# A change to a kernel

A Trainium2 kernel in Tile. Each change is traced through the code before it is run; then its result is given, and at the end why.

## The inputs

From the reference program:

~~~python
D_MODEL = 1024
BATCH = 1
SEQ = 1024
DEPTH = 1
HEAD_DIM = 64
DSA_HEADS = 8
DSA_WIDTH = DSA_HEADS * HEAD_DIM
IDX_HEADS = 8
IDX_DIM = 32
TOPK_MAX = 256
DIFF_HEADS = 4
DIFF_DIM = 64
DIFF_VDIM = 2 * DIFF_DIM
DIFF_QK_WIDTH = DIFF_HEADS * 2 * DIFF_DIM
DIFF_WIDTH = DIFF_HEADS * DIFF_VDIM
DIFF_SUBLN_EPS = 1e-5
N_BRANCH = 2
ROPE_THETA = 500000.0
ROT_FRACTION = 4
ROT_DIM_HEAD = HEAD_DIM // ROT_FRACTION
ROT_DIM_IDX = IDX_DIM // ROT_FRACTION
Q_BLOCK = 128
FFN_MULT = 256
D_FF = -(-8 * D_MODEL // (3 * FFN_MULT)) * FFN_MULT
NORM_EPS = 1e-6
IN_SPLITS = (
    DSA_WIDTH,
    DSA_WIDTH,
    DSA_WIDTH,
    IDX_HEADS * IDX_DIM,
    IDX_DIM,
    IDX_HEADS,
    DIFF_QK_WIDTH,
    DIFF_QK_WIDTH,
    DIFF_WIDTH,
    N_BRANCH * D_MODEL,
)
D_IN = sum(IN_SPLITS)
kernel_name = 'hybrid_dsa_diffattn_gated_block'
_drawn_inputs = setup_inputs
def setup_inputs(seed: int = 0) -> dict:
    key = jax.random.key(seed)
    ks = jax.random.split(key, 20)
    f32 = jnp.float32
    def normal(k, shape, std):
        return jax.random.normal(k, shape, dtype=f32) * std
    def gain(k, shape):
        return 1.0 + normal(k, shape, 0.02)
    return {
        'x': normal(ks[0], (BATCH, SEQ, D_MODEL), 1.0),
        'positions': jnp.broadcast_to(jnp.arange(SEQ, dtype=jnp.int32), (BATCH, SEQ)),
        'norm_mix_g': gain(ks[1], (DEPTH, D_MODEL)),
        'w_in': normal(ks[2], (DEPTH, D_MODEL, D_IN), D_MODEL ** -0.5),
        'idx_k_norm_g': gain(ks[3], (DEPTH, IDX_DIM)),
        'idx_k_norm_b': normal(ks[4], (DEPTH, IDX_DIM), 0.02),
        'diff_lambda_q1': normal(ks[5], (DEPTH, DIFF_DIM), 0.1),
        'diff_lambda_k1': normal(ks[6], (DEPTH, DIFF_DIM), 0.1),
        'diff_lambda_q2': normal(ks[7], (DEPTH, DIFF_DIM), 0.1),
        'diff_lambda_k2': normal(ks[8], (DEPTH, DIFF_DIM), 0.1),
        'diff_subln_g': gain(ks[9], (DEPTH, DIFF_VDIM)),
        'gate_b': normal(ks[10], (DEPTH, N_BRANCH * D_MODEL), 0.02),
        'w_branch_dsa': normal(ks[11], (DEPTH, DSA_WIDTH, D_MODEL), DSA_WIDTH ** -0.5),
        'w_branch_diff': normal(ks[12], (DEPTH, DIFF_WIDTH, D_MODEL), DIFF_WIDTH ** -0.5),
        'w_out': normal(ks[13], (DEPTH, D_MODEL, D_MODEL), D_MODEL ** -0.5),
        'norm_ffn_g': gain(ks[14], (DEPTH, D_MODEL)),
        'w_ffn_in': normal(ks[15], (DEPTH, D_MODEL, 2 * D_FF), D_MODEL ** -0.5),
        'w_ffn_out': normal(ks[16], (DEPTH, D_FF, D_MODEL), D_FF ** -0.5),
        'norm_final_g': gain(ks[17], (D_MODEL,)),
    }
def setup_inputs(seed=0):
    import zlib
    import numpy as np
    out = dict(_drawn_inputs(seed))
    spreads = {}
    factors = {'norm_mix_g': 2.824,
     'idx_k_norm_g': 8.0,
     'idx_k_norm_b': 8.0,
     'diff_lambda_q1': 8.0,
     'diff_lambda_k2': 3.304,
     'diff_subln_g': 5.651,
     'gate_b': 8.0,
     'norm_ffn_g': 4.165,
     'norm_final_g': 2.872}
    for name, (base, spread) in spreads.items():
        noise = np.random.default_rng([zlib.crc32(name.encode()), seed]).standard_normal(out[name].shape)
        drawn = base * np.exp(spread * noise) if base else spread * noise
        out[name] = __import__('jax').numpy.asarray(drawn.astype(out[name].dtype))
    for name, factor in factors.items():
        out[name] = (out[name] * factor).astype(out[name].dtype)
    return out
~~~

## The kernel

This version passes the check below. Parts that the changes do not touch are left out, as marked.

~~~python
import math
from contextlib import ExitStack
import concourse.bass as bass
import concourse.tile as tile
from concourse import mybir
from concourse._compat import with_exitstack
F32 = mybir.dt.float32
F32R = mybir.dt.float32r
BF = mybir.dt.bfloat16
I32 = mybir.dt.int32
AF = mybir.ActivationFunctionType
OP = mybir.AluOpType
AX = mybir.AxisListType
PSUM = bass.MemoryType.PSUM
DRAM = bass.MemoryType.DRAM
P = 128
S = 1024
D = 1024
NT = S // P
KC = D // P
F = 2816
NF = F // P
N_TOP = 256
DROP = 2
LAM_INIT = 0.8 - 0.6 * math.exp(-0.3 * 0)
EPS = 1e-6
SUB_EPS = 1e-5
BIG = 1e30
FILL = -3.4028235e38
GONE = -3.3e38
FREQ = [1.0, 0.1939227432012558, 0.03760603070259094, 0.007292664609849453,
        0.0014142135623842478, 0.00027424818836152554, 5.3182957344688475e-05,
        1.0313385246263351e-05]
def _pi_parts():
    v, parts = 2.0 * math.pi, []
    for _ in range(4):
        e = math.floor(math.log2(v)) - 7
        p = math.floor(v / 2.0 ** e) * 2.0 ** e
        parts.append(p)
        v -= p
    return parts
@with_exitstack
def block_kernel(ctx, tc, x, pos, g_mix, w_qk, w_v, q_scale, w_idx, w_gate, ikg, ikb, lams, sub_g, gate_b,
                 w_bdsa, w_bdiff, w_out, g_ffn, w_ffi, w_ffo, g_fin, out):
    nc = tc.nc
    V, A, G, T = nc.vector, nc.scalar, nc.gpsimd, nc.tensor
    const = ctx.enter_context(tc.tile_pool(name="const", bufs=1))
    dram = ctx.enter_context(tc.tile_pool(name="scratch", bufs=1, space=DRAM))
    ps = ctx.enter_context(tc.tile_pool(name="ps", bufs=2, space=PSUM))
    small = ctx.enter_context(tc.tile_pool(name="small", bufs=10))
    def mm_bank():
        return ps.tile([P, 512], F32, name="mm")
    def tr_bank():
        return ps.tile([P, 4, P], F32, name="tr")
    def big_bank():
        return ps.tile([P, 2, 512], F32, name="big")
    ident = const.tile([P, P], F32, name="ident")
    caus = const.tile([P, P], F32, name="caus")
    zero = const.tile([P, P], F32, name="zero")
    G.memset(zero, 0.0)
    G.memset(ident, 1.0)
    G.affine_select(ident, ident, pattern=[[-1, P]], compare_op=OP.is_equal, fill=0.0, base=0,
                    channel_multiplier=1)
    G.affine_select(caus, zero, pattern=[[-1, P]], compare_op=OP.is_ge, fill=BIG, base=0,
                    channel_multiplier=1)
    def column(src, n, name):
        t = const.tile([P, n], F32, name=name)
        nc.sync.dma_start(t, src)
        return t
    def row(src, n, name, pool=const):
        t = pool.tile([P, n], F32, name=name, bufs=1)
        nc.sync.dma_start(t, bass.AP(tensor=src.tensor, offset=src.offset, ap=[[0, P], [1, n]]))
        return t
    nhalf = const.tile([P, NT], F32, name="nhalf")
    G.memset(nhalf, -0.5)
    def rsqrt(dst, ssq, n, eps):
        k = ssq.shape[-1]
        v = small.tile([P, NT], F32, name="rs_v")
        V.tensor_scalar(v[:, :k], ssq, 1.0 / n, eps, op0=OP.mult, op1=OP.add)
        G.tensor_tensor(dst, v[:, :k], nhalf[:, :k], op=OP.pow)
    def split(hi, lo, src, lo_eng):
        A.activation(hi, src, AF.Copy)
        lo_eng.tensor_sub(lo, src, hi.bitcast(F32))
    qk_hi = [dram.tile([64, 16, S], F32, name=f"qkh{g}") for g in range(2)]
    qk_lo = [dram.tile([64, 16, S], F32, name=f"qkl{g}") for g in range(2)]
    v_dr = [dram.tile([NT, P, 512], F32, name=f"vdr{g}") for g in range(2)]
    gate_dr = [dram.tile([P, S], F32, name=f"gdr{c}") for c in range(16)]
    mb_dr = [dram.tile([P, S], F32, name=f"mbdr{c}") for c in range(KC)]
    PASS = ((0, 0), (1, 0), (0, 1))
    class Weights:
        def __init__(self, pool, raw, n, tag=""):
            self.pool, self.raw, self.n, self.tag = pool, raw, n, tag
        def get(self, src, lo_eng=G, tag="", n=None):
            w = src.shape[-1]
            raw = self.pool.tile([P, 1024], F32, name="raw", bufs=self.raw)
            nc.sync.dma_start(raw[:, :w], src)
            hi = self.pool.tile([P, 1024], F32R, name="whi" + tag, bufs=n or self.n)
            lo = self.pool.tile([P, 1024], F32R, name="wlo" + tag, bufs=n or self.n)
            split(hi[:, :w], lo[:, :w], raw[:, :w], lo_eng)
            return hi, lo
    def norm(pool, xt, grow, **kw):
        h = pool.tile([P, D], F32, **(kw or {"name": "h"}))
        sq = small.tile([P, 1], F32, name="ssq")
        A.activation(h, xt, AF.Square, accum_out=sq)
        r = small.tile([P, 1], F32, name="rstd")
        rsqrt(r, sq, D, EPS)
        V.scalar_tensor_tensor(h, xt, r, grow, op0=OP.mult, op1=OP.mult)
        return h
    def to_T(h, hi, lo):
        for q in range(2):
            pt = tr_bank()
            for j in range(4):
                k = q * 4 + j
                T.transpose(pt[:, j, :], h[:, k * P:(k + 1) * P], ident)
            split(hi[:, q * 4:q * 4 + 4, :], lo[:, q * 4:q * 4 + 4, :], pt, V)
    def halves(i):
        ext = (i + 1) * P
        return (1, ext) if ext <= 512 else (2, ext // 2)
    ph = ExitStack()
    bs = ExitStack()
    bp = bs.enter_context(tc.tile_pool(name="bias", bufs=1, side="right"))
    bias = [bp.tile([P, (i + 1) * P], BF, name=f"bias{i}") for i in range(NT)]
# ... lines 123 to 126 left out
    hp = ph.enter_context(tc.tile_pool(name="hT", bufs=1))
    hT = [hp.tile([P, KC, S], F32R, name="hT_hi"), hp.tile([P, KC, S], F32R, name="hT_lo")]
    kst_p = ph.enter_context(tc.tile_pool(name="work", bufs=1))
    work = {i: kst_p.tile([P, (i + 1) * P], F32, name=f"score{i}") for i in range(2, NT)}
    wp1 = ph.enter_context(tc.tile_pool(name="w1", bufs=1))
    W = Weights(wp1, 2, 4)
    def rope(eng, pool, xv, tabs, half, **kw):
        x1, x2 = xv[..., 0:half], xv[..., half:2 * half]
        shp = list(x1.shape)
        a = pool.tile([shp[0], 2] + shp[1:], F32, name="rope_a", **kw)
        b = pool.tile([shp[0], 2] + shp[1:], F32, name="rope_b", **kw)
        eng.tensor_mul(a[:, 0], x1, tabs[0])
        eng.tensor_mul(a[:, 1], x2, tabs[1])
        eng.tensor_mul(b[:, 0], x2, tabs[2])
        eng.tensor_mul(b[:, 1], x1, tabs[3])
        eng.tensor_add(x1, a[:, 0], b[:, 0])
        eng.tensor_add(x2, a[:, 1], b[:, 1])
    late = ExitStack()
    ip = late.enter_context(tc.tile_pool(name="idx", bufs=2))
    kst = ip.tile([P, S], F32R, name="kst", bufs=1)
    IX = ip.tile([P, NT, 296], F32, name="ix", bufs=1)
    def idx_proj(t):
        pt = mm_bank()
        n = 0
        for k in range(KC):
            for a, b in PASS:
                T.matmul(pt[:, :296], lhsT=hT[a][:, k, t * P:(t + 1) * P],
                         rhs=wi[k // 2][b][:, (k % 2) * 296:(k % 2) * 296 + 296],
                         start=n == 0, stop=n == 23)
                n += 1
        A.activation(IX[:, t, :], pt[:, :296], AF.Copy)
    def idx_keys(rp):
        kx = IX[:, :, 256:288]
        bc = [P, NT, 32]
        mu = small.tile([P, NT], F32, name="mu")
        V.tensor_reduce(mu, kx, axis=AX.X, op=OP.add)
        V.tensor_scalar(mu, mu, 1.0 / 32, None, op0=OP.mult)
        V.tensor_sub(kx, kx, mu[:, :, None].to_broadcast(bc))
        kj = sp.tile([P, 512], F32, name="xx", bufs=4)[:, :256].rearrange("p (t d) -> p t d", t=NT)
        V.tensor_mul(kj, kx, kx)
        kvar = small.tile([P, NT], F32, name="kvar")
        V.tensor_reduce(kvar, kj, axis=AX.X, op=OP.add)
        kr = small.tile([P, NT], F32, name="krs")
        rsqrt(kr, kvar, 32, EPS)
        V.tensor_mul(kx, kx, kr[:, :, None].to_broadcast(bc))
        V.tensor_mul(kx, kx, kg[:, None, :].to_broadcast(bc))
        V.tensor_add(kx, kx, kb[:, None, :].to_broadcast(bc))
        tabs = [tb[:, :, j:j + 1, :].to_broadcast([P, NT, 9, 4]) for tb in (csI, snI) for j in range(2)]
        rope(V, rp, IX[:, :, 0:288].rearrange("p t (m d) -> p t m d", d=32), tabs, 4)
        V.tensor_scalar(IX[:, :, 288:296], IX[:, :, 288:296], 1.0 / 16, None, op0=OP.mult)
        V.tensor_scalar(IX[:, DROP, 288:296], IX[:, DROP, 288:296], -1.0, None, op0=OP.mult)
    def idx_kT(g):
        k4 = ip.tile([P, 4, 4, 32], F32, name="q4", bufs=1)
        A.activation(k4, IX[:, 4 * g:4 * g + 4, None, 256:288].to_broadcast([P, 4, 4, 32]), AF.Copy)
        tr = tr_bank()
        for j in range(4):
            T.transpose(tr[:, j, :], k4[:, j].rearrange("p a b -> p (a b)"), ident)
        ksl = kst[:, g * 512:(g + 1) * 512]
        tf = tr.rearrange("p a b -> p (a b)")
        A.activation(ksl, tf, AF.Copy)
        for q0 in (32, 96):
            V.tensor_sub(ksl[q0:q0 + 32], tf[q0:q0 + 32], ksl[q0:q0 + 32].bitcast(F32))
    ready = {"t": 1}
    def idx_q(t, g, qst):
        q4 = ip.tile([P, 4, 4, 32], F32, name="q4", bufs=1)
        A.activation(q4, IX[:, t, g * P:(g + 1) * P].rearrange("p (h d) -> p h d", h=4)
                     [:, :, None, :].to_broadcast([P, 4, 4, 32]), AF.Copy)
        tr = tr_bank()
        for j in range(4):
            T.transpose(tr[:, j, :], q4[:, j].rearrange("p a b -> p (a b)"), ident)
        A.activation(qst[:, 4 * g:4 * g + 4, :], tr, AF.Copy)
        V.tensor_sub(qst[64:128, 4 * g:4 * g + 4, :], tr[64:128],
                     qst[64:128, 4 * g:4 * g + 4, :].bitcast(F32))
    def logits_gen():
        nq = None
        for t in range(2, NT):
            ext = (t + 1) * P
            ix = IX[:, t, :]
            if nq is None:
                nq = ip.tile([P, 8, P], F32R, name="qst")
# ... lines 207 to 210 left out
            for h in range(8):
# ... lines 212 to 215 left out
                rl = ip.tile([P, S], F32, name="rl")
# ... lines 217 to 225 left out
                if h in (3, 5) and t + 1 < NT:
                    if h == 3:
                        nq = ip.tile([P, 8, P], F32R, name="qst")
# ... lines 229 to 238 left out
    def topk_gen():
        for t in range(2, NT):
# ... lines 241 to 243 left out
            for _ in range((ext - N_TOP if t == DROP else N_TOP) // 8):
                m8 = small.tile([P, 8], F32, name="m8")
# ... lines 246 to 255 left out
    def pump(us, lg):
        debt["us"] += us
        for _ in range(lg):
            c = next(lg_it, None)
            if c is None:
                break
            debt["us"] -= c
        while debt["us"] > 0:
            c = next(tk_it, None)
            if c is None:
                debt["us"] = 0.0
                break
            debt["us"] -= c
    with tc.tile_pool(name="xin", bufs=2) as xp:
        xts = {}
        def load_x(i):
            xts[i] = xp.tile([P, D], F32, name="xt")
            nc.sync.dma_start(xts[i], x[i * P:(i + 1) * P, :])
        load_x(0)
        grow = row(g_mix, D, "grow", xp)
        load_x(1)
        hs = {0: norm(xp, xts[0], grow)}
        wi = [W.get(w_idx[j], V if j % 2 else G) for j in range(4)]
        for i in range(NT + 1):
            if i + 2 < NT:
# ... lines 281 to 283 left out
            if i < NT:
                to_T(hs.pop(i), hT[0][:, :, i * P:(i + 1) * P], hT[1][:, :, i * P:(i + 1) * P])
            if 0 <= i - 1 < NT:
                idx_proj(i - 1)
        posi = const.tile([P, NT], I32, name="posi")
        nc.sync.dma_start(posi, pos)
        gb = column(gate_b, 16, "gb")
        sg = column(sub_g, 1, "sg")
        V.tensor_scalar(sg, sg, 1.0 - LAM_INIT, None, op0=OP.mult)
        qs = column(q_scale, 1, "qs")
        kg = row(ikg, 32, "kg")
        kb = row(ikb, 32, "kb")
        lam_t = row(lams, 256, "lam_t")
    posf = const.tile([P, NT], F32, name="posf")
    V.tensor_copy(posf, posi)
    sp = late.enter_context(tc.tile_pool(name="stage", bufs=2))
    tabT = [sp.tile([P, S], F32, name=f"tab{j}", bufs=1) for j in range(2)]
    csI = const.tile([P, NT, 2, 4], F32, name="csI")
    snI = const.tile([P, NT, 2, 4], F32, name="snI")
    MAGIC = 1.5 * 2.0 ** 23
    with tc.tile_pool(name="rope", bufs=1, side="right") as rp:
        ang = rp.tile([P, NT, 8], F32, name="ang")
        kk = rp.tile([P, NT, 8], F32, name="kk")
        kh = rp.tile([P, NT, 8], F32, name="kh")
        sn = rp.tile([P, NT, 8], F32, name="sn")
        cs = rp.tile([P, NT, 8], F32, name="cs")
        for f in range(8):
            V.tensor_scalar(ang[:, :, f], posf, FREQ[f], None, op0=OP.mult)
        V.tensor_scalar(kk, ang, 1.0 / (2.0 * math.pi), None, op0=OP.mult)
        V.tensor_scalar(kk, kk, MAGIC, None, op0=OP.add)
        V.tensor_scalar(kk, kk, -MAGIC, None, op0=OP.add)
# ... lines 315 to 317 left out
        for c in _pi_parts():
            V.scalar_tensor_tensor(ang, kh, -c, ang, op0=OP.mult, op1=OP.add)
            V.scalar_tensor_tensor(ang, kk, -c, ang, op0=OP.mult, op1=OP.add)
        V.tensor_scalar(ang, ang, 3.1415925, -3.1415925, op0=OP.min, op1=OP.max)
        A.activation(sn, ang, AF.Sin)
        A.activation(cs, ang, AF.Abs)
        V.tensor_scalar(cs, cs, -1.0, math.pi / 2, op0=OP.mult, op1=OP.add)
        A.activation(cs, cs, AF.Sin)
        for j in range(2):
            V.tensor_copy(csI[:, :, j, :], cs[:, :, 0:8:2])
            V.tensor_scalar(snI[:, :, j, :], sn[:, :, 0:8:2], 2.0 * j - 1.0, None, op0=OP.mult)
        for j, src in enumerate((cs, sn)):
            for g in range(2):
                wide = sp.tile([P, 512], F32, name="xx", bufs=4).rearrange("p (t a b) -> p t a b", t=4, a=8)
                V.tensor_copy(wide, src[:, 4 * g:4 * g + 4, :, None].to_broadcast([P, 4, 8, 16]))
                tr = tr_bank()
                for i in range(4):
                    T.transpose(tr[:, i, :], wide[:, i].rearrange("p a b -> p (a b)"), ident)
                A.activation(tabT[j][:, g * 512:(g + 1) * 512], tr.rearrange("p a b -> p (a b)"), AF.Copy)
        idx_keys(rp)
    nlam = const.tile([P, 1], F32, name="nlam")
    lsc = const.tile([P, 2, 64], F32, name="lsc")
    lsm = const.tile([P, 2], F32, name="lsm")
    lv = lam_t.rearrange("p (a b c) -> p a b c", a=2, b=2)
    V.tensor_mul(lsc, lv[:, :, 0, :], lv[:, :, 1, :])
    V.tensor_reduce(lsm, lsc, axis=AX.X, op=OP.add)
    A.activation(lsm, lsm, AF.Exp)
    V.tensor_sub(nlam, lsm[:, 1:2], lsm[:, 0:1])
    V.tensor_scalar(nlam, nlam, -LAM_INIT, None, op0=OP.add)
    srcs = []
    for br in range(2):
        srcs += [w_qk[br, c] for c in range(8)]
    srcs += [w_v[g, j] for g in range(4) for j in range(2)] + [w_gate[c] for c in range(16)]
    wt = {}
    def fetch(n):
        if n < len(srcs) and n not in wt:
            wt[n] = W.get(srcs[n])
    def chunk_mm(dst, w, u):
        n = 0
        for k in range(KC):
            for a, b in PASS:
                T.matmul(dst, lhsT=w[b][:, k * P:(k + 1) * P], rhs=hT[a][:, k, u * 512:(u + 1) * 512],
                         start=n == 0, stop=n == 23)
                n += 1
    def store(br, c, u, hi, lo):
        for t, dr in ((hi, qk_hi), (lo, qk_lo)):
            nc.sync.dma_start(dr[br].rearrange("d m s -> (d m) s")[c * P:(c + 1) * P, u * 512:(u + 1) * 512],
                              t.bitcast(F32))
    def st_tiles():
        return sp.tile([P, 512], F32R, name="st_hi", bufs=3), sp.tile([P, 512], F32R, name="st_lo", bufs=3)
    fetch(0)
    fetch(1)
    extra = [lambda: idx_kT(0), lambda: idx_kT(1)]
    def fill(us):
        if extra:
            extra.pop(0)()
        else:
            pump(us, 2)
    roped = []
    FC = 1
    def flush():
        while roped:
            b_, u_, outs = roped.pop()
            for c_, o in enumerate(outs):
                hi, lo = st_tiles()
                split(hi, lo, o, V)
                store(b_, c_, u_, hi, lo)
    for br in range(2):
        w0 = 8 * br
        for u in range(2):
            fetch(w0 + 2 + u)
            xx = []
            for c in range(2):
                pt = mm_bank()
                chunk_mm(pt, wt[w0 + c], u)
                xx.append(sp.tile([P, 512], F32, name="xx", bufs=4))
# ... lines 394 to 398 left out
            ra = sp.tile([P, 512], F32, name="ra", bufs=1)
            rb = sp.tile([P, 512], F32, name="rb", bufs=1)
# ... lines 401 to 407 left out
        for c in range(2, 8):
            fetch(w0 + c + 2)
            for u in range(2):
                pt = mm_bank()
                chunk_mm(pt, wt[w0 + c], u)
                hi, lo = st_tiles()
                A.activation(hi, pt, AF.Copy, scale=qs[:, 0:1])
                V.scalar_tensor_tensor(lo, pt, qs[:, 0:1], hi.bitcast(F32), op0=OP.mult, op1=OP.subtract)
                store(br, c, u, hi, lo)
                if u == FC:
                    flush()
                fill(4.7)
    for g in range(4):
        w0 = 16 + 2 * g
        for s in range(4):
            if s % 2 == 0:
                fetch(w0 + 2 + s // 2)
            pt = mm_bank().rearrange("p (a b) -> p a b", a=2)
            for tt in range(2):
                t = 2 * s + tt
                n = 0
                for k in range(KC):
                    for a, b in PASS:
                        T.matmul(pt[:, tt, :], lhsT=hT[a][:, k, t * P:(t + 1) * P],
                                 rhs=wt[w0 + k // 4][b][:, (k % 4) * 256:(k % 4) * 256 + 256],
                                 start=n == 0, stop=n == 23)
                        n += 1
            xe = sp.tile([P, 512], F32, name="xx", bufs=4).rearrange("p (a b) -> p a b", a=2)
            A.activation(xe, pt, AF.Copy)
            nc.sync.dma_start(v_dr[g // 2][2 * s:2 * s + 2].rearrange("c p d -> p c d")
                              [:, :, g % 2 * 256:(g % 2 + 1) * 256], xe)
            fill(5.0)
    pump(0.0, 100)
    late.close()
    sp = ph.enter_context(tc.tile_pool(name="gst", bufs=2))
    stk = bs.enter_context(tc.tile_pool(name="stk", bufs=4, side="right"))
    causw = stk.tile([P, S], BF, name="causw", bufs=1)
    G.memset(causw[:, :S - P], 0.0)
    V.tensor_copy(causw[:, S - P:], caus)
    def load_map(br, m):
        q = stk.tile([P, S], F32R, name="qs")
        kh_ = stk.tile([P, S], F32R, name="khs")
        kl_ = stk.tile([P, S], F32R, name="kls")
        for j in range(2):
            rows = slice(j * 64, j * 64 + 64)
            nc.sync.dma_start(q[rows].bitcast(F32), (qk_lo if j else qk_hi)[br][:, m, :])
            nc.sync.dma_start(kh_[rows].bitcast(F32), qk_hi[br][:, 8 + m, :])
            nc.sync.dma_start(kl_[rows].bitcast(F32), qk_lo[br][:, 8 + m, :])
        return q, kh_, kl_
    def load_v(br, pr):
        v = stk.tile([P, NT, P], F32, name="vt", bufs=2)
        nc.sync.dma_start(v, v_dr[br].rearrange("c p d -> p c d")[:, :, pr * P:(pr + 1) * P])
        return v
    maps, vals = {}, {}
    def load_head(br, h):
        if (br, h) in vals or h >= 4:
            return
        for m in range(2):
            maps[br, 2 * h + m] = load_map(br, 2 * h + m)
        vals[br, h] = load_v(br, h)
    load_head(0, 0)
    for c in range(16):
        fetch(24 + c + 2)
        gt = big_bank()
        for u in range(2):
            chunk_mm(gt[:, u, :], wt[24 + c], u)
        ge = sp.tile([P, S], F32, name="ge")
        A.activation(ge, gt.rearrange("p a b -> p (a b)"), AF.Sigmoid, bias=gb[:, c:c + 1])
        nc.sync.dma_start(gate_dr[c], ge)
        if c == 15:
            A.activation(small.tile([P, 1], F32, name="warm"), ge[:, 0:1], AF.Exp)
        pump(10.2, 0)
    pump(1000.0, 0)
    ph.close()
    at = ExitStack()
    W2 = Weights(at.enter_context(tc.tile_pool(name="w2", bufs=1)), 2, 4)
    op_ = at.enter_context(tc.tile_pool(name="oT", bufs=1))
    oT = [op_.tile([P, 4, S], F32R, name="oT_hi"), op_.tile([P, 4, S], F32R, name="oT_lo")]
    at1 = ExitStack()
    ap_ = at1.enter_context(tc.tile_pool(name="att", bufs=2))
    SP, WL = 1, 1
    PR = {'diff_A0': 20, 'diff_A1': 20}
    BO = 1
    LB, LC, LD, NP = 2, 3, 7, 3
    NM = 3
    ORDER = (7, 0, 6, 1, 5, 2, 4, 3)
    def scores(mp, t):
        q, kh_, kl_ = mp
        nh, w = halves(t)
        n = max(w, 256)
        sp_ = big_bank()
        for u in range(nh):
            for j, kk_ in enumerate((kh_, kl_)):
                T.matmul(sp_[:, u, :n], lhsT=q[:, t * P:(t + 1) * P], rhs=kk_[:, u * w:u * w + n],
                         start=j == 0, stop=j == 1)
        return sp_[:, :nh, :w], nh
    def transposed(pm, t, on_act):
        at_ = ap_.tile([P, NT, P], F32, name="pT", bufs=2)
        for c0 in range(0, t + 1, 4):
            n = min(4, t + 1 - c0)
            tr = tr_bank()
            for c in range(n):
                T.transpose(tr[:, c, :], pm[:, (c0 + c) * P:(c0 + c + 1) * P], ident)
            if c0 in on_act:
                A.activation(at_[:, c0:c0 + n, :], tr[:, :n, :], AF.Copy)
            else:
                V.tensor_copy(at_[:, c0:c0 + n, :], tr[:, :n, :])
        return at_
    def pv(at_, t, v, sl_=slice(0, P)):
        o = mm_bank()
        for c in range(t + 1):
            T.matmul(o[:, sl_], lhsT=at_[:, c, :], rhs=v[:, c, sl_], start=c == 0, stop=c == t)
        return o
    def finish_T(o_rows, chunk, scale):
        for half in range(2):
            tr = tr_bank()
            for j in range(4):
                T.transpose(tr[:, j, :], o_rows[:, half * 4 + j, :], ident)
            tf = tr.rearrange("p a b -> p (a b)")
            hi, lo = (o[:, chunk, half * 512:half * 512 + 512] for o in oT)
            if scale is None:
                split(hi, lo, tf, V)
            else:
                A.activation(hi, tf, AF.Copy, scale=scale)
                V.scalar_tensor_tensor(lo, tf, scale, hi.bitcast(F32), op0=OP.mult, op1=OP.subtract)
    def branch(wb, c):
        bt = big_bank()
        n = 0
        for k in range(4):
            for a, b in PASS:
                for u in range(2):
                    T.matmul(bt[:, u, :], lhsT=wb[k][b][:, c * P:(c + 1) * P],
                             rhs=oT[a][:, k, u * 512:(u + 1) * 512], start=n == 0, stop=n == 11)
                n += 1
        return bt.rearrange("p a b -> p (a b)")
    class Unit:
        pass
    rows_of = {}
    def rows_tile(key):
        if key not in rows_of:
            rows_of[key] = ap_.tile([P, NT, P], F32, name="oh")
        return rows_of[key]
    def diff_Q(u, m):
        sv, nh = scores(maps[0, 2 * u.h + m], u.t)
        ms = ap_.tile([P, S], F32, name="ms", bufs=NM)
        mx = small.tile([P, 1], F32, name="mx")
        V.tensor_tensor_reduce(ms[:, :u.ext].rearrange("p (u w) -> p u w", u=nh), sv,
                               causw[:, S - u.ext:].rearrange("p (u w) -> p u w", u=nh), 1.0,
                               -FILL, OP.add, OP.min, accum_out=mx)
        pm = ap_.tile([P, S], F32, name=f"pm{m}", bufs=2 if m else NP)
        sm = small.tile([P, 1], F32, name="sm")
        A.activation(pm[:, :u.ext], ms[:, :u.ext], AF.Exp, bias=mx, scale=-1.0, accum_out=sm)
        u.pm.append(pm)
        u.sm.append(sm)
    def diff_A0(u):
        u.pm, u.sm = [], []
        diff_Q(u, 0)
    def diff_A1(u):
        diff_Q(u, 1)
    def diff_X(u):
        u.rc = small.tile([P, 1], F32, name="rc")
        V.reciprocal(u.rc, u.sm[0])
        cf = small.tile([P, 1], F32, name="cf")
        V.reciprocal(cf, u.sm[1])
        V.scalar_tensor_tensor(cf, u.sm[0], nlam, cf, op0=OP.mult, op1=OP.mult)
        p0, p1 = u.pm[0][:, :u.ext], u.pm[1][:, :u.ext]
        V.scalar_tensor_tensor(p0, p1, cf, p0, op0=OP.mult, op1=OP.add)
    def diff_B(u):
        u.pT = transposed(u.pm[0], u.t, (0, 4))
    def diff_C(u):
        o = pv(u.pT, u.t, vals[0, u.h])
        ob = rows_tile((0, u.h))
        A.activation(ob[:, u.t, :], o[:, :P], AF.Copy, scale=u.rc)
        if u.last:
            jk = ap_.tile([P, S], F32, name="gt").rearrange("p (a b) -> p a b", a=NT)
            G.tensor_mul(jk, ob, ob)
            ssq = small.tile([P, NT], F32, name="ssq8")
            V.tensor_reduce(ssq, jk, axis=AX.X, op=OP.add)
            rs = small.tile([P, NT], F32, name="rs8")
            rsqrt(rs, ssq, P, SUB_EPS)
            G.tensor_mul(ob, ob, rs[:, :, None].to_broadcast([P, NT, P]))
    def diff_D(u):
        if u.last:
            finish_T(rows_of.pop((0, u.h)), u.h, sg[:, 0:1])
            if u.h == 2:
                u.wb.extend(W2.get(w_bdiff[k]) for k in range(4))
    def dsa_A(u):
        sv, nh = scores(maps[1, u.m], u.t)
        ms = ap_.tile([P, S], F32, name="ms", bufs=NM)
        msv = ms[:, :u.ext].rearrange("p (u w) -> p u w", u=nh)
        mx = small.tile([P, 1], F32, name="mx")
        V.tensor_tensor_reduce(msv, sv, bias[u.t].rearrange("p (u w) -> p u w", u=nh), 1.0,
                               -FILL, OP.add, OP.min, accum_out=mx)
        u.pm = ap_.tile([P, S], F32, name="pm0", bufs=NP)
        u.sm = small.tile([P, 1], F32, name="sm")
        A.activation(u.pm[:, :u.ext], ms[:, :u.ext], AF.Exp, bias=mx, scale=-1.0, accum_out=u.sm)
    def dsa_B(u):
        u.rc = small.tile([P, 1], F32, name="rc")
        V.reciprocal(u.rc, u.sm)
        u.pT = transposed(u.pm, u.t, (0,))
    def dsa_C(u):
        o = pv(u.pT, u.t, vals[1, u.h], slice(u.m % 2 * 64, u.m % 2 * 64 + 64))
        lo = u.m % 2 * 64
        oa = rows_tile((1, u.h))
        A.activation(oa[:, u.t, lo:lo + 64], o[:, lo:lo + 64], AF.Copy, scale=u.rc)
    def dsa_D(u):
        if u.chunk is not None:
            c, hf = u.chunk // 2, u.chunk % 2
            if hf == 0:
                u.st.gt = ap_.tile([P, S], F32, name="gt")
                nc.sync.dma_start(u.st.gt, gate_dr[8 + c])
            gt = u.st.gt[:, hf * 512:hf * 512 + 512]
            bt = mm_bank()
            n = 0
            for k in range(4):
                for a, b in PASS:
                    T.matmul(bt, lhsT=u.wb[k][b][:, c * P:(c + 1) * P],
                             rhs=oT[a][:, k, hf * 512:(hf + 1) * 512], start=n == 0, stop=n == 11)
                    n += 1
            V.tensor_mul(gt, bt, gt)
            nc.sync.dma_start(mb_dr[c][:, hf * 512:hf * 512 + 512], gt)
        if u.last and u.m % 2 == 1:
            finish_T(rows_of.pop((1, u.h)), u.h, None)
        if u.last and u.m == WL:
            wa.extend(W2.get(w_bdsa[k]) for k in range(4))
    units, wbd, wa = [], [], []
    for h in range(4):
        st = Unit()
        for j, t in enumerate(ORDER):
            u = Unit()
            u.br, u.h, u.t, u.ext, u.st, u.first, u.last = 0, h, t, (t + 1) * P, st, j == 0, j == NT - 1
            u.wb = wbd
            u.f = ((1, diff_X), (0, diff_A0), (3, diff_B), (0, diff_A1), (4, diff_C), (7, diff_D))
            units.append(u)
    chst = Unit()
    for m in range(8):
        for j, t in enumerate(ORDER):
            u = Unit()
            u.br, u.m, u.h, u.t, u.ext, u.first, u.last = 1, m, m // 2, t, (t + 1) * P, j == 0, j == NT - 1
            u.wb = wbd
            n = 8 * m + j
            u.st = chst
            u.chunk = n // SP if n % SP == 0 and n // SP < 2 * KC else None
            u.f = ((0, dsa_A), (LB, dsa_B), (LC, dsa_C), (LD, dsa_D))
            units.append(u)
    for i in range(len(units) + 9):
        if i < len(units) and units[i].first:
            u = units[i]
            load_head(u.br, u.h)
            if u.br == 0 or u.m % 2 == 0:
                load_head(*((u.br, u.h + 1) if u.h < 3 or u.br else (1, 0)))
        todo = []
        for lag in range(10):
            if 0 <= i - lag < len(units):
                u = units[i - lag]
                todo += [(j + (u.br == 0 and 0), f, u) for j, (l, f) in enumerate(u.f) if l == lag]
        for _, f, u in sorted(todo, key=lambda z: z[0]):
            o = PR.get(f.__name__, 0)
            if o:
                with tc.high_priority(offset=o):
                    f(u)
            else:
                f(u)
    at1.close()
    bs.close()
    fr = ExitStack()
    acp = ctx.enter_context(tc.tile_pool(name="actAB", bufs=1, side="right"))
    actA = [acp.tile([P, KC, 512], F32R, name=f"actA{a}") for a in range(2)]
    actB = [acp.tile([P, KC, 512], F32R, name=f"actB{a}") for a in range(2)]
    wo_s = ctx.enter_context(ExitStack())
    W3 = Weights(wo_s.enter_context(tc.tile_pool(name="wo", bufs=1, side="right")), 2, 4)
    with tc.tile_pool(name="mw", bufs=2) as mw:
        wot = {}
        def fetch_o(n):
            if n < 8 and n not in wot:
                wot[n] = W3.get(w_out[n // 2, n % 2])
        def load_gate(c):
            gt = mw.tile([P, S], F32, name="gt")
            mb = mw.tile([P, S], F32, name="mb")
            nc.sync.dma_start(gt, gate_dr[c])
            nc.sync.dma_start(mb, mb_dr[c])
            return gt, mb
# ... lines 690 to 702 left out
    fx = ctx.enter_context(tc.tile_pool(name="fx", bufs=1))
    x2 = [fx.tile([P, D], F32, name=f"x2_{i}") for i in range(NT)]
    actC = [fx.tile([P, KC, 512], F32R, name=f"actC{a}") for a in range(2)]
# ... lines 706 to 708 left out
    VF = (3,)
    def fetch_g(n):
        if n < 2 * NF and n not in wgu:
            wgu[n] = W3.get(w_ffi[n // 2 + (n % 2) * NF], V if n in VF else G)
    with tc.tile_pool(name="h2in", bufs=2) as xp:
        grow = row(g_ffn, D, "grow", xp)
        hq = {}
        LH, NH = 2, 3
        def h2_T(i):
            act = actC if i < 4 else actA
            sl = slice(i % 4 * P, i % 4 * P + P)
            to_T(hq.pop(i), act[0][:, :, sl], act[1][:, :, sl])
# ... lines 721 to 744 left out
    with tc.tile_pool(name="wf", bufs=1) as wf, tc.tile_pool(name="fa", bufs=2) as fa:
        WF = Weights(wf, 2, 2)
        def slot(f):
            return [b.rearrange("p (s a) c -> p s (a c)", a=2)[:, f % 3, :] for b in actB]
        def ffn_out(items, i, u):
            pt = (mm_bank if u else tr_bank)()
            pt = pt if u else pt.rearrange("p a b -> p (a b)")
            n = 0
            for f, w in items:
                a_ = slot(f)
                for a, b in PASS:
                    T.matmul(pt, lhsT=a_[a][:, i * P:(i + 1) * P], rhs=w[b][:, u * 512:(u + 1) * 512],
                             start=n == 0, stop=n == 3 * len(items) - 1)
                    n += 1
            sl = slice(u * 512, u * 512 + 512)
            V.tensor_add(x2[i][:, sl], pt, x2[i][:, sl])
        done = []
        for f in range(NF):
# ... lines 763 to 767 left out
            for u in range(2):
                gu = big_bank()
                for j, w in enumerate((wg_, wu)):
# ... lines 771 to 776 left out
                    if j == 0:
                        si = fa.tile([P, 512], F32, name="si")
# ... lines 779 to 788 left out
        grow = wf.tile([P, D], F32, name="raw", bufs=2)
        nc.sync.dma_start(grow, bass.AP(tensor=g_fin.tensor, offset=g_fin.offset, ap=[[0, P], [1, D]]))
        for i in range(NT):
            sq = small.tile([P, 2], F32, name="ssq2")
            for u in range(2):
                sl = slice(u * 512, u * 512 + 512)
                ffn_out(done, i, u)
                si = fa.tile([P, 512], F32, name="si")
                A.activation(si, x2[i][:, sl], AF.Square, accum_out=sq[:, u:u + 1])
            V.tensor_add(sq[:, 0:1], sq[:, 0:1], sq[:, 1:2])
            r = small.tile([P, 1], F32, name="rstd")
# ... lines 800 to 804 left out
def _layout(i):
    import numpy as np
    def f(n):
        return np.asarray(i[n])
    def cols(v):
        return np.ascontiguousarray(np.asarray(v).reshape(-1, P).T)
    def moving(w, n, m):
        c = w.shape[1] // n
        return np.ascontiguousarray(
            w.reshape(-1, m, P, c, n).transpose(3, 0, 2, 1, 4).reshape(c, -1, P, m * n))
    def station(w):
        c = w.shape[1] // P
        return np.ascontiguousarray(
            w.reshape(-1, P, c, P).transpose(2, 1, 0, 3).reshape(c, P, -1))
# ... lines 819 to 824 left out
    for lo in (1832, 0):
# ... lines 826 to 829 left out
    a["q_scale"] = np.tile(np.repeat(np.float32([-0.125, 1.0]), 8), 8).reshape(P, 1)
# ... lines 831 to 845 left out
_ORDER = ["x", "pos", "g_mix", "w_qk", "w_v", "q_scale", "w_idx", "w_gate", "ikg", "ikb", "lams", "sub_g", "gate_b",
          "w_bdsa", "w_bdiff", "w_out", "g_ffn", "w_ffi", "w_ffo", "g_fin"]
def kernel(**inputs):
# ... lines 849 to 853 left out
    for name in _ORDER:
        v = lay[name]
        arrays[f"in_{name}_dram"] = v
        args.append(nc.dram_tensor(f"in_{name}_dram", v.shape, mybir.dt.from_np(v.dtype),
                                   kind="ExternalInput").ap())
    args.append(nc.dram_tensor("out_0_dram", (S, D), F32, kind="ExternalOutput").ap())
# ... lines 860 to 864 left out
~~~

## The check

Each version is built for the chip and then run in the instruction-level simulator with its race detector on. The run must end, and the outputs must be finite and agree with the reference within bounds. A version can fail by a data race, a semaphore race, a deadlock, NaN or inf, wrong values, a read of memory that it has not written, or a refusal by the build. The simulator fills memory that was never written with NaN and refuses most reads of bytes that still belong to an earlier tile. Tile gives a tile its slot at its first write; tiles of one tag take their slots in the order in which the code first writes them, while other ready work may be reordered; a deadlock over slots is found when the kernel is built.

## Change 1, to the kernel above

~~~diff
--- before.py
+++ after.py
@@ -83,7 +83,9 @@
         lo_eng.tensor_sub(lo, src, hi.bitcast(F32))
     qk_hi = [dram.tile([64, 16, S], F32, name=f"qkh{g}") for g in range(2)]
     qk_lo = [dram.tile([64, 16, S], F32, name=f"qkl{g}") for g in range(2)]
-    v_dr = [dram.tile([NT, P, 512], F32, name=f"vdr{g}") for g in range(2)]
+    v_dr = dram.tile([NT, P, 512], F32, name="vdr")
+    vs_dr = dram.tile([NT, P, 1024], F32, name="vsdr")
+    o_dr = [dram.tile([4, P, S], F32, name=f"odr{a}") for a in range(2)]
     gate_dr = [dram.tile([P, S], F32, name=f"gdr{c}") for c in range(16)]
     mb_dr = [dram.tile([P, S], F32, name=f"mbdr{c}") for c in range(KC)]
     PASS = ((0, 0), (1, 0), (0, 1))
@@ -432,10 +434,18 @@
                                  rhs=wt[w0 + k // 4][b][:, (k % 4) * 256:(k % 4) * 256 + 256],
                                  start=n == 0, stop=n == 23)
                         n += 1
-            xe = sp.tile([P, 512], F32, name="xx", bufs=4).rearrange("p (a b) -> p a b", a=2)
-            A.activation(xe, pt, AF.Copy)
-            nc.sync.dma_start(v_dr[g // 2][2 * s:2 * s + 2].rearrange("c p d -> p c d")
-                              [:, :, g % 2 * 256:(g % 2 + 1) * 256], xe)
+            if g < 2:
+                xe = sp.tile([P, 512], F32, name="xx", bufs=4).rearrange("p (a b) -> p a b", a=2)
+                A.activation(xe, pt, AF.Copy)
+                nc.sync.dma_start(v_dr[2 * s:2 * s + 2].rearrange("c p d -> p c d")
+                                  [:, :, g * 256:(g + 1) * 256], xe)
+            else:
+                for tt, xs in enumerate(st_tiles()):
+                    src = pt[:, tt, :].rearrange("p (j s d) -> p j s d", j=2, s=2)
+                    xv = xs.rearrange("p (j s d) -> p j s d", j=2, s=4)
+                    A.activation(xv[:, :, 0:4:3, :], src, AF.Copy)
+                    V.tensor_sub(xv[:, :, 1:3, :], src, xv[:, :, 0:4:3, :].bitcast(F32))
+                    nc.sync.dma_start(vs_dr[2 * s + tt][:, (g - 2) * 512:(g - 1) * 512], xs.bitcast(F32))
             fill(5.0)
     pump(0.0, 100)
     late.close()
@@ -444,27 +454,29 @@
     causw = stk.tile([P, S], BF, name="causw", bufs=1)
     G.memset(causw[:, :S - P], 0.0)
     V.tensor_copy(causw[:, S - P:], caus)
-    def load_map(br, m):
-        q = stk.tile([P, S], F32R, name="qs")
-        kh_ = stk.tile([P, S], F32R, name="khs")
-        kl_ = stk.tile([P, S], F32R, name="kls")
-        for j in range(2):
-            rows = slice(j * 64, j * 64 + 64)
-            nc.sync.dma_start(q[rows].bitcast(F32), (qk_lo if j else qk_hi)[br][:, m, :])
-            nc.sync.dma_start(kh_[rows].bitcast(F32), qk_hi[br][:, 8 + m, :])
-            nc.sync.dma_start(kl_[rows].bitcast(F32), qk_lo[br][:, 8 + m, :])
-        return q, kh_, kl_
-    def load_v(br, pr):
-        v = stk.tile([P, NT, P], F32, name="vt", bufs=2)
-        nc.sync.dma_start(v, v_dr[br].rearrange("c p d -> p c d")[:, :, pr * P:(pr + 1) * P])
-        return v
+    def load_maps(br, h):
+        kl_ = stk.tile([P, S], F32R, name="kls", bufs=2)
+        for m in range(2):
+            q = stk.tile([P, S], F32R, name="qs")
+            kh_ = stk.tile([P, S], F32R, name="khs")
+            for j in range(2):
+                rows = slice(j * 64, j * 64 + 64)
+                nc.sync.dma_start(q[rows].bitcast(F32), (qk_hi if j == m else qk_lo)[br][:, 2 * h + m, :])
+                nc.sync.dma_start(kh_[rows].bitcast(F32), qk_hi[br][:, 8 + 2 * h + m, :])
+            own = slice(m * 64, m * 64 + 64)
+            nc.sync.dma_start(kl_[own].bitcast(F32), qk_lo[br][:, 8 + 2 * h + m, :])
+            maps[br, 2 * h + m] = q, kh_, kl_, own
+    def load_v(br, n):
+        if (br, n) in vals or n >= (8 if br else 4):
+            return
+        vals[br, n] = v = stk.tile([P, NT, P], F32R if br else F32, name="vt", bufs=3)
+        nc.sync.dma_start(v.bitcast(F32), (vs_dr if br else v_dr).rearrange("c p d -> p c d")[:, :, n * P:(n + 1) * P])
     maps, vals = {}, {}
     def load_head(br, h):
-        if (br, h) in vals or h >= 4:
+        if (br, 2 * h) in maps or h >= 4:
             return
-        for m in range(2):
-            maps[br, 2 * h + m] = load_map(br, 2 * h + m)
-        vals[br, h] = load_v(br, h)
+        load_maps(br, h)
+        load_v(br, 2 * h if br else h)
     load_head(0, 0)
     for c in range(16):
         fetch(24 + c + 2)
@@ -488,35 +500,34 @@
     SP, WL = 1, 1
     PR = {'diff_A0': 20, 'diff_A1': 20}
     BO = 1
-    LB, LC, LD, NP = 2, 3, 7, 3
+    LX, LB, LC, LD, NP = 1, 2, 4, 7, 3
+    NSP = -(-16 * SP // 16)
     NM = 3
     ORDER = (7, 0, 6, 1, 5, 2, 4, 3)
+    ORDER2 = (7, 6, 0, 1, 5, 4, 2, 3)
     def scores(mp, t):
-        q, kh_, kl_ = mp
+        q, kh_, kl_, own = mp
         nh, w = halves(t)
         n = max(w, 256)
         sp_ = big_bank()
         for u in range(nh):
-            for j, kk_ in enumerate((kh_, kl_)):
-                T.matmul(sp_[:, u, :n], lhsT=q[:, t * P:(t + 1) * P], rhs=kk_[:, u * w:u * w + n],
-                         start=j == 0, stop=j == 1)
+            cols = slice(u * w, u * w + n)
+            T.matmul(sp_[:, u, :n], lhsT=q[:, t * P:(t + 1) * P], rhs=kh_[:, cols], start=True, stop=False)
+            T.matmul(sp_[:, u, :n], lhsT=q[own, t * P:(t + 1) * P], rhs=kl_[own, cols], start=False, stop=True)
         return sp_[:, :nh, :w], nh
-    def transposed(pm, t, on_act):
-        at_ = ap_.tile([P, NT, P], F32, name="pT", bufs=2)
+    def transposed(pm, t):
+        at_ = ap_.tile([P, 2, S], F32, name="wide", bufs=4)[:, 0, :].rearrange("p (a b) -> p a b", a=NT)
         for c0 in range(0, t + 1, 4):
             n = min(4, t + 1 - c0)
             tr = tr_bank()
             for c in range(n):
                 T.transpose(tr[:, c, :], pm[:, (c0 + c) * P:(c0 + c + 1) * P], ident)
-            if c0 in on_act:
-                A.activation(at_[:, c0:c0 + n, :], tr[:, :n, :], AF.Copy)
-            else:
-                V.tensor_copy(at_[:, c0:c0 + n, :], tr[:, :n, :])
+            A.activation(at_[:, c0:c0 + n, :], tr[:, :n, :], AF.Copy)
         return at_
-    def pv(at_, t, v, sl_=slice(0, P)):
+    def pv(at_, t, v):
         o = mm_bank()
         for c in range(t + 1):
-            T.matmul(o[:, sl_], lhsT=at_[:, c, :], rhs=v[:, c, sl_], start=c == 0, stop=c == t)
+            T.matmul(o[:, :P], lhsT=at_[:, c, :], rhs=v[:, c, :], start=c == 0, stop=c == t)
         return o
     def finish_T(o_rows, chunk, scale):
         for half in range(2):
@@ -545,7 +556,7 @@
     rows_of = {}
     def rows_tile(key):
         if key not in rows_of:
-            rows_of[key] = ap_.tile([P, NT, P], F32, name="oh")
+            rows_of[key] = ap_.tile([P, S], F32, name="gt").rearrange("p (a b) -> p a b", a=NT)
         return rows_of[key]
     def diff_Q(u, m):
         sv, nh = scores(maps[0, 2 * u.h + m], u.t)
@@ -554,7 +565,7 @@
         V.tensor_tensor_reduce(ms[:, :u.ext].rearrange("p (u w) -> p u w", u=nh), sv,
                                causw[:, S - u.ext:].rearrange("p (u w) -> p u w", u=nh), 1.0,
                                -FILL, OP.add, OP.min, accum_out=mx)
-        pm = ap_.tile([P, S], F32, name=f"pm{m}", bufs=2 if m else NP)
+        pm = ap_.tile([P, 2, S], F32, name="wide", bufs=4)[:, 0, :] if m else ap_.tile([P, S], F32, name="pm0", bufs=NP)
         sm = small.tile([P, 1], F32, name="sm")
         A.activation(pm[:, :u.ext], ms[:, :u.ext], AF.Exp, bias=mx, scale=-1.0, accum_out=sm)
         u.pm.append(pm)
@@ -573,13 +584,13 @@
         p0, p1 = u.pm[0][:, :u.ext], u.pm[1][:, :u.ext]
         V.scalar_tensor_tensor(p0, p1, cf, p0, op0=OP.mult, op1=OP.add)
     def diff_B(u):
-        u.pT = transposed(u.pm[0], u.t, (0, 4))
+        u.pT = transposed(u.pm[0], u.t)
     def diff_C(u):
         o = pv(u.pT, u.t, vals[0, u.h])
         ob = rows_tile((0, u.h))
         A.activation(ob[:, u.t, :], o[:, :P], AF.Copy, scale=u.rc)
         if u.last:
-            jk = ap_.tile([P, S], F32, name="gt").rearrange("p (a b) -> p a b", a=NT)
+            jk = ap_.tile([P, 2, S], F32, name="wide", bufs=4)[:, 0, :].rearrange("p (a b) -> p a b", a=NT)
             G.tensor_mul(jk, ob, ob)
             ssq = small.tile([P, NT], F32, name="ssq8")
             V.tensor_reduce(ssq, jk, axis=AX.X, op=OP.add)
@@ -601,15 +612,49 @@
         u.pm = ap_.tile([P, S], F32, name="pm0", bufs=NP)
         u.sm = small.tile([P, 1], F32, name="sm")
         A.activation(u.pm[:, :u.ext], ms[:, :u.ext], AF.Exp, bias=mx, scale=-1.0, accum_out=u.sm)
+    def dsa_X(u):
+        rc = small.tile([P, 1], F32, name="rc")
+        V.reciprocal(rc, u.sm)
+        G.tensor_scalar(u.pm[:, :u.ext], u.pm[:, :u.ext], rc, None, op0=OP.mult)
     def dsa_B(u):
-        u.rc = small.tile([P, 1], F32, name="rc")
-        V.reciprocal(u.rc, u.sm)
-        u.pT = transposed(u.pm, u.t, (0,))
+        pr = u.pr
+        if not hasattr(pr, "pT"):
+            pr.pT = [ap_.tile([P, NT, 2, P], F32R, name="wide", bufs=4) for _ in range(2)]
+            for part in pr.pT:
+                G.memset(part[:, u.t | 1, 0, :], 0.0)
+        j = u.t % 2
+        for c0 in range(0, u.t + 1, 4):
+            n = min(4, u.t + 1 - c0)
+            tr = tr_bank()
+            for c in range(n):
+                T.transpose(tr[:, c, :], u.pm[:, (c0 + c) * P:(c0 + c + 1) * P], ident)
+            split(pr.pT[0][:, c0:c0 + n, j, :], pr.pT[1][:, c0:c0 + n, j, :], tr[:, :n, :], V)
     def dsa_C(u):
-        o = pv(u.pT, u.t, vals[1, u.h], slice(u.m % 2 * 64, u.m % 2 * 64 + 64))
-        lo = u.m % 2 * 64
-        oa = rows_tile((1, u.h))
-        A.activation(oa[:, u.t, lo:lo + 64], o[:, lo:lo + 64], AF.Copy, scale=u.rc)
+        pr = u.pr
+        pr.n += 1
+        if pr.n < 2:
+            return
+        o = mm_bank()
+        v = vals[1, u.m]
+        top = u.t | 1
+        for c in range(top + 1):
+            for a in range(2):
+                T.matmul(o[:, :256], lhsT=v[:, c, :], rhs=pr.pT[a][:, c].rearrange("p j t -> p (j t)"),
+                         start=c == 0 and a == 0, stop=c == top and a == 1)
+        r = u.m % 2 * 64
+        own, oth = slice(r, r + 64), slice(64 - r, 128 - r)
+        aux = ap_.tile([P, 256], F32, name="aux")
+        A.activation(aux[own], o[oth, :256], AF.Copy)
+        cols = slice(u.t // 2 * 256, u.t // 2 * 256 + 256)
+        if u.h < NSP:
+            hi, lo = (ap_.tile([P, 256], F32R, name=f"so{a}")[own] for a in range(2))
+        else:
+            hi, lo = (x_[own, u.h, cols] for x_ in oT)
+        V.tensor_add(aux[own], o[own, :256], aux[own])
+        split(hi, lo, aux[own], G)
+        if u.h < NSP:
+            for dr, x_ in zip(o_dr, (hi, lo)):
+                nc.sync.dma_start(dr[u.h, own, cols], x_.bitcast(F32))
     def dsa_D(u):
         if u.chunk is not None:
             c, hf = u.chunk // 2, u.chunk % 2
@@ -626,8 +671,10 @@
                     n += 1
             V.tensor_mul(gt, bt, gt)
             nc.sync.dma_start(mb_dr[c][:, hf * 512:hf * 512 + 512], gt)
-        if u.last and u.m % 2 == 1:
-            finish_T(rows_of.pop((1, u.h)), u.h, None)
+        if u.last and u.m == WL:
+            for h in range(NSP):
+                for dr, x_ in zip(o_dr, oT):
+                    nc.sync.dma_start(x_[:, h, :].bitcast(F32), dr[h])
         if u.last and u.m == WL:
             wa.extend(W2.get(w_bdsa[k]) for k in range(4))
     units, wbd, wa = [], [], []
@@ -641,19 +688,24 @@
             units.append(u)
     chst = Unit()
     for m in range(8):
-        for j, t in enumerate(ORDER):
+        prs = {}
+        for j, t in enumerate(ORDER2):
             u = Unit()
+            u.pr = prs.setdefault(t // 2, Unit())
+            u.pr.n = 0
             u.br, u.m, u.h, u.t, u.ext, u.first, u.last = 1, m, m // 2, t, (t + 1) * P, j == 0, j == NT - 1
             u.wb = wbd
             n = 8 * m + j
             u.st = chst
             u.chunk = n // SP if n % SP == 0 and n // SP < 2 * KC else None
-            u.f = ((0, dsa_A), (LB, dsa_B), (LC, dsa_C), (LD, dsa_D))
+            u.f = ((0, dsa_A), (LX, dsa_X), (LB, dsa_B), (LC, dsa_C), (LD, dsa_D))
             units.append(u)
     for i in range(len(units) + 9):
         if i < len(units) and units[i].first:
             u = units[i]
             load_head(u.br, u.h)
+            if u.br:
+                load_v(1, u.m + 1)
             if u.br == 0 or u.m % 2 == 0:
                 load_head(*((u.br, u.h + 1) if u.h < 3 or u.br else (1, 0)))
         todo = []
~~~

### Trace

1. The diff, hunk by hunk.
- DRAM: `v_dr` becomes one tile, and `vs_dr` [8,128,1024] and `o_dr` [4,128,1024] ×2 are new.
- V projection: `g < 2` goes through `xx` as before; `g >= 2` makes hi/lo in `st_hi`/`st_lo` and stores to `vs_dr`.
- Loads: `kls` drops from 4 to 2 slots, `vt` grows from 2 to 3 slots, and `own` joins each map.
- `scores`: the second matmul contracts 64 rows.
- `att` pool: tags `pm1`, `pT`, `oh` go; `wide` (4 × [P,2,S]), `aux`, `so0`, `so1` come.
- DSA: `dsa_X` is new, `dsa_B`/`dsa_C` work on pairs, `dsa_D` reloads `oT` from `o_dr`, and `ORDER2`, `LX`, `LC` = 4, `NSP` are set.

2. V layout. `src` is [P, j2, s2, 64] and `xv` is [P, j2, s4, 64]. `0:4:3` puts hi in blocks 0 and 3; `1:3` puts lo in blocks 1 and 2. A pair of heads is therefore hi0, lo0, lo1, hi1. Slice `n*P` gives [hi0|lo0] for an even head and [lo1|hi1] for an odd one. In `dsa_C`, `r = 64` for odd m, so `own` holds the hi product and `oth` the lo product. Columns `(g-2)*512` for g = 2, 3 cover n = 0..7. The layout agrees with its reader.

3. Does `scores` read an unwritten half of `kls`? Only `kl_[own]` is written, and the matmul reads `kl_[own, cols]`. `q[own]` comes from `qk_hi` through `j == m`, so the products are qhi·khi + qlo·khi + qhi·klo. Start partitions 0 and 64 are legal row positions. Each `scores` call takes its own `big` tile, so a bank passes between row positions 0 and 64 only after VectorE has read the earlier scores; within one tile, the skill page on TensorE says matmuls stay in program order. Closed.

4. Pair tiles. For pair (7,6), the first B writes chunks 0..7 of j=1, and `G.memset(part[:, u.t | 1, 0, :], 0.0)` fills chunk 7 of j=0. The second B (t=6) writes j=0 chunks 0..6. For (0,1), t=0 comes first: top = 1, the memset fills chunk 1 of j=0, t=0 writes chunk 0, and t=1 writes j=1 chunks 0..1. C reads chunks 0..`top`, all written. `u.pr.n` reaches 2 only at the second C. Its start flag appears once over the same 256 columns.

5. `wide` slots. A DSA pair takes two slots at its first B (dsa time 2) and frees them at its second C (time 1+4 = 5). The next pair starts at 4 and the third at 6, after that C. Two pairs take four slots. In the diff branch, `pm1`, two `pT` and `jk` make four. No cycle appears.

6. `gt` slots. Rows of head h live from time 8h+4 to 8h+14, overlapping only the next head from 8h+12. The gate `gt` starts at time 39, after head 3 ends at 38. Two slots serve. `vt`: at time 32 the load of (1,2) waits for C of (0,3), which ends at 35 and needs only loads issued earlier. No deadlock.

7. Engines. `A.activation(aux[own], o[oth, :256])` moves between starts 0 and 64. `V.tensor_add` has one PSUM input. `split(..., G)` and `G.tensor_scalar` touch SBUF only. `split(..., tr, V)` keeps GpSimd off PSUM. All legal.

8. Is `oT` free when `dsa_C` writes it directly? In dsa time, chunk 15 (c=7, hf=1) runs in D of n=15 at 15+7 = 22 and reads `oT[a][:, k, 512:1024]` for k = 0..3. Head 1 begins at m=2: n=16 (t=7) and n=17 (t=6). C of n=17 runs at 17+4 = 21 with `u.h = 1`, and `NSP = 1` sends it to `oT`, writing rows 0:64, head 1, `cols` = 768:1024. The write is emitted one step before the read. The tracked order preserves exactly that, so chunk 15 reads DSA values in place of diff head 1. That gives wrong `mb_dr[7]` for tokens 768..1023. This is a certain value fault if the kernel builds. The reload of head 0 itself is sound: it follows chunk 15 in the same function, and `o_dr[.][0]` is complete at time 19.

9. Space in the attention phase, per partition, with `at`, `at1`, `bs`, `const` and `small` open.
- `w2`: raw 2×4096, whi 4×4096, wlo 4×4096 = 40960.
- `oT`: 2×16384 = 32768.
- `att`: ms 3×4096, pm0 3×4096, gt 2×4096, wide 4×8192, aux 2×1024, so0 and so1 4×1024 = 71680.
- `stk`: causw 2048, qs 16384, khs 16384, kls 8192, vt 12288 = 55296.
- `bias`: 36×256 = 9216.
These total 209920, which is 205 KiB.

10. The remainder. `const`: ident, caus, zero 1536; lam_t 1024; lsc 512; csI and snI 512; kg and kb 256; gb 64; seven small ones at 32 = 224; total 4128. `small`: 15 visible tags (rs_v, ssq, rstd, mu, kvar, krs, m8, warm, mx, sm, rc, cf, ssq8, rs8, ssq2) × 10 × 32 = 4800. The sum is 218848 bytes, 213.7 KiB. The Trainium skill's SBUF page gives 224 KiB active less 16 KiB of DMA scratch, about 208 KiB = 212992. The excess is about 6,000 bytes. Even with `small` at zero, 214048 exceeds it.

11. Is the count off by something the passing code contradicts? The same sum before the change: att 57344 (ms 12288, pm0 12288, pm1, pT, oh, gt 8192 each), stk 59392, the rest equal. That makes 199680 + 8928 = 208608, under the limit. The passing rope phase: hT 65536, work 16896, w1 40960, bias 9216, idx 4096+9472+2048+8192+8192 = 32000, stage 32768, rope pool 1280+4608, plus 8928 = 212192. That lies just under 208 KiB. Both fit 208 KiB. The growth is `att` +14336 less `stk` 4096, that is +10240, more than the roughly 4,200 left.

12. Left out: the lines of `kernel` that build `nc`, so a smaller scratch setting cannot be excluded. In that case step 8 decides and the values are wrong.

13. Weighing. Two faults stand. The space overflow is met at build time, before any value exists; the early overwrite of `oT` head 1 would be met only in a run. The forecast is a refusal by the build for lack of SBUF, with wrong values as the alternative if the limit is higher than stated.

Verdict before the run: the build refuses it (chance of passing: 5 in 100).

### Result

The version was refused by the build.

~~~text
AssertionError: memset: ap has dtype dt.float32r, which MEMSET cannot write (the compiler back end fails NEFF generation with NCC_IXCG864, an ISA check); memset a float32 bitcast of the access pattern instead, ap.bitcast(dt.float32), which fills it with the constant's float32 bits (a float32r matmul truncates the low 12 mantissa bits of whatever the tile holds)
  line 913, in kernel: block_kernel(tc, *args)
  line 722, in block_kernel: f(u)
  line 624, in dsa_B: G.memset(part[:, u.t | 1, 0, :], 0.0)
~~~

## Trying a fix

The message names `G.memset(part[:, u.t | 1, 0, :], 0.0)` in `dsa_B`. Change 1 allocates both parts of `pr.pT` as `F32R`, and MEMSET cannot write float32r. Step 4 checked which chunks this zero covers, not its dtype. The zero must stay: `dsa_C` contracts through `top` for both tokens blocks, so the missing chunk is read. A float32 bitcast writes the same zero bits; the other printed memsets are float32 or bfloat16. Two later faults from the trace are mended along with it. Step 8: head 1 must also pass through `o_dr`, reloaded after its own last pair, so `NSP` counts the lag `LD - LC`. Step 10: about 6,000 bytes must go; `NM` at 2 frees 4096, and single buffers for `aux`, `so0`, `so1` free 3072.

~~~diff
--- before.py
+++ after.py
@@ -502,6 +502,6 @@
     BO = 1
     LX, LB, LC, LD, NP = 1, 2, 4, 7, 3
-    NSP = -(-16 * SP // 16)
-    NM = 3
+    NSP = -(-(16 * SP + LD - LC) // 16)
+    NM = 2
     ORDER = (7, 0, 6, 1, 5, 2, 4, 3)
     ORDER2 = (7, 6, 0, 1, 5, 4, 2, 3)
@@ -622,5 +622,5 @@
             pr.pT = [ap_.tile([P, NT, 2, P], F32R, name="wide", bufs=4) for _ in range(2)]
             for part in pr.pT:
-                G.memset(part[:, u.t | 1, 0, :], 0.0)
+                G.memset(part[:, u.t | 1, 0, :].bitcast(F32), 0.0)
         j = u.t % 2
         for c0 in range(0, u.t + 1, 4):
@@ -644,9 +644,9 @@
         r = u.m % 2 * 64
         own, oth = slice(r, r + 64), slice(64 - r, 128 - r)
-        aux = ap_.tile([P, 256], F32, name="aux")
+        aux = ap_.tile([P, 256], F32, name="aux", bufs=1)
         A.activation(aux[own], o[oth, :256], AF.Copy)
         cols = slice(u.t // 2 * 256, u.t // 2 * 256 + 256)
         if u.h < NSP:
-            hi, lo = (ap_.tile([P, 256], F32R, name=f"so{a}")[own] for a in range(2))
+            hi, lo = (ap_.tile([P, 256], F32R, name=f"so{a}", bufs=1)[own] for a in range(2))
         else:
             hi, lo = (x_[own, u.h, cols] for x_ in oT)
@@ -672,8 +672,7 @@
             V.tensor_mul(gt, bt, gt)
             nc.sync.dma_start(mb_dr[c][:, hf * 512:hf * 512 + 512], gt)
-        if u.last and u.m == WL:
-            for h in range(NSP):
-                for dr, x_ in zip(o_dr, oT):
-                    nc.sync.dma_start(x_[:, h, :].bitcast(F32), dr[h])
+        if u.last and u.m % 2 == 1 and u.h < NSP:
+            for dr, x_ in zip(o_dr, oT):
+                nc.sync.dma_start(x_[:, u.h, :].bitcast(F32), dr[u.h])
         if u.last and u.m == WL:
             wa.extend(W2.get(w_bdsa[k]) for k in range(4))
~~~

The bitcast removes the refused dtype. `NSP` becomes 2: head 0 is reloaded after chunk 15 at dsa time 22, head 1 at 38, after its last C at 35. The space total falls to 211680 of about 212,800 bytes. Every user of the narrowed tags precedes the next first write in the code, so no slot cycle arises. Left-out tiles could still exceed the small margin, and the new pair path has never run, so a pass is only somewhat likelier than not. Chance of passing: 57 in 100.

The patched version passed the check.

The run confirms the bitcast, which cures the refusal; the patched version was not run on a chip. "about 6,000 bytes must go" and "head 1 must also pass through `o_dr`" are untested: neither was run without its mend, the first guesses at left-out lines, and a later write could have served the second. Given up: a third `ms` slot, second `aux`, `so0`, `so1` slots and head 1's direct write.

## Why change 1 failed

The deciding rule comes from the message: MEMSET cannot write float32r. The message ties this to no memory or engine; the run met it on GpSimd into SBUF. Before the change `transposed` filled a float32 `pT` by copies, and `pv` read only the chunks those copies had written, so no fill was needed. The bits of 0.0 are all zero, so the truncation of low mantissa bits changes nothing.

On a chip. The build refuses this version, so no program exists and nothing reaches a chip.

The trace in hindsight. The outcome was right, but the cause forecast in step 13 from the count in steps 9 to 11, lack of space, is not the one that stopped the build.

Step 7, "All legal.", holds at most for the operations it lists: it leaves out the new `G.memset` on F32R, quoted in step 4, which is refused. Step 13, "Two faults stand", misses this memset, which was met first.

Recounted, 218848 against about 208 KiB holds, an excess of about 6,000, if left-out lines allocate nothing more and the scratch is 16 KiB. The overflow was not run: the patched version frees 7168 bytes in the same try.

Step 8's order, a write at 21 before chunk 15's read at 22, holds by recount but was not run either: the patched version sends head 1 through `o_dr` and reloads it at 38.

To carry over. When a change adds a memset or turns its target tile into float32r, check the dtype of the memset's access pattern as well as its memory and engine; a float32r pattern is filled through a float32 bitcast.
